# A change to a kernel

A Trainium2 kernel in Tile. Each change is traced through the code before it is run; then its result is given, and at the end why.

## The inputs

From the reference program:

~~~python
D_MODEL = 1024
BATCH = 1
SEQ = 256
DEPTH = 1
D_MIX = D_MODEL
POOL_WIDTH = D_MIX // 4
POOL_WINDOWS = (2, 4, 8, 16)
N_POOL_GROUPS = len(POOL_WINDOWS)
POOL_GROUP_DIM = POOL_WIDTH // N_POOL_GROUPS
SSD_WIDTH = D_MIX - POOL_WIDTH
SSD_HEAD_DIM = 64
SSD_HEADS = SSD_WIDTH // SSD_HEAD_DIM
SSD_GROUPS = 4
SSD_HEADS_PER_GROUP = SSD_HEADS // SSD_GROUPS
SSD_STATE = 128
SSD_CONV = 4
SSD_CHUNK = 128
SSD_CONV_DIM = SSD_WIDTH + 2 * SSD_GROUPS * SSD_STATE
IN_PROJ_DIM = POOL_WIDTH + SSD_WIDTH + SSD_CONV_DIM + SSD_HEADS
N_EXPERT_GROUPS = 4
EXPERTS_PER_GROUP = 8
N_EXPERTS = N_EXPERT_GROUPS * EXPERTS_PER_GROUP
TOP_K = 2
EXPERT_FF = 512
MOE_BLOCK = 128
NORM_EPS = 1e-6
MEM_LEN = 256
MLA_NOPE = 128
MLA_ROPE = 64
MLA_V = 128
MLA_HEADS = D_MODEL // MLA_V
MLA_KV_RANK = 256
GLA_HEADS = 4
GLA_DK = D_MODEL // 2 // GLA_HEADS
GLA_DV = D_MODEL // GLA_HEADS
GLA_GATE_RANK = 16
GLA_GATE_NORMALIZER = 16.0
GLA_CHUNK = 64
MEM_HEADS = 4
MEM_DQK = 64
N_BRANCHES = 3
def setup_inputs(seed=0):
    out = dict(first_inputs(seed))
    for name, value in second_inputs(seed + 1).items():
        if name != "x":
            out[name + "_2"] = value
    return out
def setup_inputs(seed=0):
    import zlib
    import numpy as np
    out = dict(_drawn_inputs(seed))
    spreads = {}
    factors = {'conv_b': 2.973,
     'b_group': 8.0,
     'b_router': 3.723,
     'g_mix_2': 3.92,
     'b_gate_2': 27.073,
     'g_ckv_2': 32.594,
     'g_q_nope_2': 35.291,
     'g_k_nope_2': 38.649,
     'g_q_rope_2': 53.38,
     'g_k_rope_2': 47.509,
     'b_gla_gate_2': 25.459,
     'g_gla_out_2': 72.471,
     'g_mem_2': 28.91,
     'g_q_mem_2': 28.091,
     'g_k_mem_2': 22.442,
     'g_ffn_2': 12.485}
    for name, (base, spread) in spreads.items():
        noise = np.random.default_rng([zlib.crc32(name.encode()), seed]).standard_normal(out[name].shape)
        drawn = base * np.exp(spread * noise) if base else spread * noise
        out[name] = __import__('jax').numpy.asarray(drawn.astype(out[name].dtype))
    for name, factor in factors.items():
        out[name] = (out[name] * factor).astype(out[name].dtype)
    return out
~~~

## The kernel

This version passes the check below. Parts that the changes do not touch are left out, as marked.

~~~python
from collections import deque
from contextlib import ExitStack
import numpy as np
import concourse.bass as bass
import concourse.tile as tile
from concourse import mybir
F32 = mybir.dt.float32
F32R = mybir.dt.float32r
I32 = mybir.dt.int32
AF = mybir.ActivationFunctionType
OP = mybir.AluOpType
AX = mybir.AxisListType
T = 256
D = 1024
# ... lines 15 to 17 left out
COLS = {}
# ... lines 19 to 37 left out
class Loader:
# ... lines 39 to 42 left out
    def add(self, *loads, xb=False, cond=False):
        for f in loads:
            self.ready.append([])
            self.plan.append((f, xb, cond, self.ready[-1]))
        self.pump()
    def pump(self):
        i = 0
        while i < len(self.plan) and self.free:
            f, xb, cond, got = self.plan[i]
            fit = [t for t in self.free if (xb or t.shape[1] == RING) and (not cond or t.name in self.written)]
            if not fit or (cond and not self.known):
# ... lines 54 to 56 left out
                continue
# ... lines 58 to 62 left out
            got.append(t)
    def next(self):
        return self.ready.popleft()[0]
# ... lines 66 to 71 left out
class Kern:
# ... lines 73 to 78 left out
    def name(self, s):
        self.uid += 1
        return f"{s}{self.uid}"
    def load(self, src, n):
        return lambda t: self.nc.sync.dma_start(out=t[:, :n], in_=src)
    def pst(self, tag):
        p = self.psmm if tag == "mm" and self.psmm else self.ps
        return p.tile([128, 512], F32, tag="bank", name=self.name(tag))
    def split(self, hi, lo, src, pool=False):
        self.nc.scalar.activation(hi, src, AF.Copy)
        if pool:
            self.nc.gpsimd.tensor_tensor(out=lo, in0=src, in1=hi.bitcast(F32), op=OP.subtract)
        else:
            self.nc.vector.tensor_tensor(out=lo, in0=src, in1=hi.bitcast(F32), op=OP.subtract)
# ... lines 93 to 95 left out
        return self.rsqrt(pool, v, n)
    def rsqrt(self, pool, v, n):
        nc = self.nc
        i = pool.tile([128, n], I32, tag=f"rq_i{n}", name=self.name("rqi"))
        nc.vector.tensor_scalar(i, v.bitcast(I32), 1, None, op0=OP.arith_shift_right)
        y = pool.tile([128, n], F32, tag=self.name("rqy"), bufs=1, name=self.name("rqy"))
        nc.vector.tensor_scalar(y.bitcast(I32), i, -1, 0x5F3759DF, op0=OP.mult, op1=OP.add)
        w = pool.tile([128, n], F32, tag=f"rq_w{n}", name=self.name("rqw"))
# ... lines 104 to 109 stand in the diff
        return y
    def col(self, name, i=0, n=1):
        o, _ = COLS[name]
        return self.pk[:, o + i:o + i + n]
    def row(self, name):
        o, w = ROWS[name]
        return self.rows[:, o:o + w]
    def keep(self, out, src, n, base, sign):
        self.nc.gpsimd.affine_select(out=out, in_=src, pattern=[[sign, n]], compare_op=OP.is_ge, fill=0.0,
                                     base=base, channel_multiplier=-sign)
    def unit(self, v, c0, w):
        k = v.shape[1]
        hi = self.sp.tile([128, 512], F32R, tag="whi", name=self.name("whi"))
        lo = self.sp.tile([128, 512], F32R, tag="wlo", name=self.name("wlo"))
        hv = hi[:, :k * w].rearrange("p (k n) -> p k n", n=w)
        lv = lo[:, :k * w].rearrange("p (k n) -> p k n", n=w)
# ... lines 126 to 130 left out
    def mm_feat(self, out, v, c0, w, xh, xl):
        nc = self.nc
        K = xh.shape[1]
# ... lines 134 to 140 left out
    def mm_tok(self, out, v, c0, w, xh, xl, start=True, stop=True):
        nc = self.nc
        K = xh.shape[1]
        for k in range(K):
            hv, lv = self.unit(v[:, k:k + 1], c0, w)
            f, l = start and k == 0, stop and k == K - 1
            for t in range(2):
                s = slice(t * 128, t * 128 + 128)
# ... lines 149 to 154 left out
    def pst2(self, tag, w):
        return [self.pst(tag)[:, :w] for _ in range(2)]
    def bcast_rows(self, y):
        p = self.pst("aux")
        for t in range(2):
            self.nc.tensor.matmul(p[:, t * 128:t * 128 + 128],
                                  y[:, t:t + 1].to_broadcast([128, 128]), self.ident,
                                  start=True, stop=True)
        return p
    def phase_a(self, lp, ctx):
        nc, tc, a, ld = self.nc, self.tc, self.a, self.ld
        sb = ctx.enter_context(tc.tile_pool(name="pa", bufs=1, side="right"))
        wk = ctx.enter_context(tc.tile_pool(name="pawk", bufs=1, side="right"))
# ... lines 168 to 178 left out
        for i, n in enumerate((524, 512, 512, 512, 512, 256)):
            ld.add(self.load(a["w_in"][:, off:off + 8 * n], 8 * n), xb=n <= 512)
            off += 8 * n
            if i == 0:
                nc.sync.dma_start(out=self.cst, in_=a["cst"])
                nc.sync.dma_start(out=self.rows, in_=a["rows"].to_broadcast([128, NROW]))
# ... lines 185 to 216 left out
        for t in range(2):
            nc.tensor.matmul(ss[:, t:t + 1], sq[:, 0, t * 128:t * 128 + 128], self.ones, start=True, stop=True)
        r1 = self.rsqrt_cols(wk, ss[:, 0:2], 2, 1.0 / D)
        mod = lp.tile([128, 48], F32, name="mod")
        adaps = {}
        def ada_part(p, q):
# ... lines 223 to 226 left out
            ch = ld.next()
# ... lines 228 to 231 left out
            for kk in range(nk):
                k = nk * q_ + kk
                for c in range(4):
                    self.last = nc.tensor.matmul(ps[32 * c:32 * c + 32, :],
                                                 sc[:, k:k + 1].to_broadcast([128, 32]),
# ... lines 237 to 244 left out
            else:
                nc.scalar.activation(st, ps, AF.Copy)
            tp = self.pst("aux")[:, :nb * 128]
            for j in range(nb):
                nc.tensor.transpose(tp[:, j * 128:j * 128 + 128], st[:, j * 128:j * 128 + 128],
                                    self.ident)
            m = p * 16 if p else 8 * (q == 1)
            o = COLS["b_ada"][0] + m
            nc.vector.tensor_tensor(
                out=mod[:, m:m + 4 * nb].rearrange("p (c j) -> p c j", j=nb),
# ... lines 255 to 262 left out
        nc.vector.tensor_tensor(out=xn, in0=xT,
                                in1=r1p[:, None, :T].to_broadcast([128, KT, T]), op=OP.mult)
        ada_part(0, 1)
        scp = lp.tile([128, 16], F32, name="scp")
        nc.vector.tensor_scalar(scp[:, 0:8], mod[:, 8:16], 1.0, None, op0=OP.add)
# ... lines 268 to 278 left out
        def conv(ps, blk, pool=False):
# ... lines 280 to 282 left out
            for s, j in ((1, 2), (2, 1), (3, 0)):
                if pool:
                    w = w1p.tile([128, T], F32, tag="cvt", name=self.name("cvw"))
                    nc.scalar.activation(w[:, s:], ps[:, :T - s], AF.Copy, scale=cw(j))
# ... lines 287 to 293 left out
        ch0 = ld.next()
# ... lines 295 to 303 left out
        for m in range(4):
            if m > 1:
                ada_part(0, m)
            if m == 3:
                hh = self.act.tile([128, KT, T], F32R, tag="hh", name="hh")
                hl = self.act.tile([128, KT, T], F32R, tag="hl", name="hl")
                for k in range(KT):
                    nc.vector.tensor_scalar(xn[:, k], xn[:, k], scp[:, k:k + 1], mod[:, k:k + 1],
                                            op0=OP.mult, op1=OP.add)
                    self.split(hh[:, k], hl[:, k], xn[:, k], pool=k % 3 == 2)
            nc.scalar.activation(xbc[:, 6 + m], feat(ch, 12 + 128 * m, h0h, h0l), AF.Copy)
# ... lines 315 to 327 left out
        for g, w in enumerate((2, 4, 8, 16)):
            nc.gpsimd.memset(band[:, g], 1.0 / w)
            nc.vector.reciprocal(band[:, g, 0:w], self.iota1[:, 0:w])
            for o, n in ((0, 256), (256, 128)):
# ... lines 332 to 334 left out
                nc.gpsimd.tensor_tensor(out=r[:, 0:128], in0=r[:, 0:128], in1=self.ident, op=OP.subtract)
        psr, psd = self.pst("mm"), self.pst("aux")
        for q in range(2):
            for o, c0, n in ((psr, 12, 512), (psd, 0, 12)):
                for i in range(4):
                    k = 4 * q + i
                    nc.tensor.matmul(o[32 * i:32 * i + 32, 0:n], mod[:, k:k + 1].to_broadcast([128, 32]),
                                     ch[:, k, c0:c0 + n], start=q == 0, stop=q == 1)
        shr = wk.tile([128, 524], F32, name="shr")
        nc.scalar.activation(shr[:, 0:512], psr, AF.Copy, scale=1.0 / 32)
        nc.vector.tensor_scalar(shr[:, 512:524], psd[:, 0:12], 1.0 / 32, None, op0=OP.mult)
        psh = self.pst("aux")
        for m in range(5):
            n = min(128, 524 - 128 * m)
            nc.tensor.matmul(psh[0:n, m:m + 1], shr[:, 128 * m:128 * m + n], self.ones, start=True, stop=True)
# ... lines 350 to 358 left out
        ch0 = ld.next()
# ... lines 360 to 363 left out
        for t in range(2):
            nc.tensor.transpose(ptd[:, t * 12:t * 12 + 12], dts[:, t * 128:t * 128 + 128],
                                self.ident[0:12, 0:12])
        sm = lambda n: s1p.tile([128, 24], F32, name=self.name(n))
        v = sm("dtv")
        nc.vector.tensor_tensor(out=v.rearrange("p (t h) -> p t h", h=12),
                                in0=ptd[:, 0:24].rearrange("p (t h) -> p t h", h=12),
                                in1=self.row("dt_bias")[:, None, :].to_broadcast([128, 2, 12]),
# ... lines 372 to 392 left out
        nc.vector.scalar_tensor_tensor(
            dta.rearrange("p (t h) -> p t h", h=12), dt.rearrange("p (t h) -> p t h", h=12), -1.0,
            ae[:, None, :].to_broadcast([128, 2, 12]), op0=OP.mult, op1=OP.mult)
# ... lines 396 to 402 left out
        for t in range(2):
            nc.tensor.transpose(pct[0:12, t * 128:t * 128 + 128], acs[:, t * 12:t * 12 + 12],
                                self.ident)
# ... lines 406 to 413 left out
        nc.vector.tensor_copy(sel, self.ident[0:12, 0:12])
# ... lines 415 to 422 left out
        for g in range(4):
            pc = self.pst("aux")
            nc.tensor.matmul(pc[:, 0:256], xbc[:, 6 + g, 0:128], xbc[:, 10 + g], start=True, stop=True)
            nc.tensor.matmul(pc[:, 256:384], xbc[:, 6 + g, 128:256], xbc[:, 10 + g, 128:256],
                             start=True, stop=True)
            nc.vector.tensor_tensor(out=cb[:, g], in0=pc[:, 0:384], in1=msk, op=OP.mult)
        xdt = s2p.tile([128, 2, 768], F32, name="xdt")
        def xblock(m, v, c0):
            conv(feat(v, c0), m)
            pt = self.pst("aux")
            for t in range(2):
                nc.tensor.transpose(pt[:, t * 128:t * 128 + 128],
                                    xbc[:, m, t * 128:t * 128 + 128], self.ident)
            nc.vector.tensor_tensor(
# ... lines 437 to 439 left out
                .to_broadcast([128, 2, 2, 64]), op=OP.mult)
        ch0 = ld.next()
# ... lines 442 to 447 left out
        ch0 = ld.next()
# ... lines 449 to 452 left out
        for t in range(2):
            nc.scalar.activation(u_tok[:, t], pu[t], AF.Copy)
# ... lines 455 to 460 left out
        def heads(b):
            ms = []
            for hi_ in range(2):
# ... lines 464 to 466 left out
                for i in range(2):
                    nc.tensor.matmul(pr[:, 0:384], sel[:, h:h + 1].to_broadcast([12, 128]),
                                     acsr[i], start=i == 0, stop=i == 1)
                sg = w1p.tile([128, 384], F32, tag="sg", name=self.name("sg"))
                nc.vector.tensor_scalar(sg[:, 0:256], pr[:, 0:256], acs[:, h:h + 1], 0.0,
                                        op0=OP.subtract, op1=OP.min)
                nc.vector.tensor_scalar(sg[:, 256:384], pr[:, 256:384], acs[:, 12 + h:13 + h], 0.0,
                                        op0=OP.subtract, op1=OP.min)
# ... lines 475 to 477 left out
                ms.append(m_)
# ... lines 479 to 497 left out
        z0, z1 = ld.next(), None
        for m in range(6):
# ... lines 500 to 504 left out
            elif m == 3:
                ld.give(z0)
                adas(7)
                z1 = ld.next()
# ... lines 509 to 526 left out
        for b in range(2):
# ... lines 528 to 535 left out
            nc.scalar.activation(pl_, pp[:, :256], AF.Copy)
# ... lines 537 to 539 left out
        for b in range(6):
            pb = self.pst("aux")
            for t in range(2):
                for q in range(2):
                    g = t * 4 + (2 * b + q) // 3
                    nc.tensor.matmul(pb[q * 64:q * 64 + 64, t * 128:t * 128 + 128],
                                     rg[:, g:g + 1].to_broadcast([128, 64]), self.ident,
# ... lines 547 to 553 left out
        nc.vector.tensor_scalar(scp[:, 8:16], mod[:, 32:40], 1.0, None, op0=OP.add)
        wr = self.col("wr", 0, 288).rearrange("p (k n) -> p k n", n=36)
        wrs = sb.tile([128, KT, 36], F32, name="wrs")
        nc.vector.tensor_tensor(out=wrs, in0=wr, in1=scp[:, 8:16, None].to_broadcast([128, KT, 36]), op=OP.mult)
        pb = self.pst("aux")
        for k in range(KT):
            nc.tensor.matmul(pb[:, 0:36], mod[:, 24 + k:25 + k].to_broadcast([128, 128]), wr[:, k],
# ... lines 561 to 570 left out
        for m in range(KT):
            if m % 4 == 0:
                ch0 = ld.next()
# ... lines 574 to 577 left out
            nc.vector.scalar_tensor_tensor(x1T[:, m], ps[:, :T], mod[:, 16 + m:17 + m],
# ... lines 579 to 588 left out
        for t in range(2):
            self.last = nc.tensor.matmul(ss[:, t:t + 1], sq1[:, t * 128:t * 128 + 128], self.ones, start=True,
                                         stop=True)
        self.r2 = r2 = self.rsqrt_cols(lp, ss[:, 0:2], 2, 1.0 / D)
        self.L = L = lp.tile([128, 2, 36], F32, name="L")
        for t in range(2):
            nc.vector.scalar_tensor_tensor(L[:, t], pl_[:, t * 36:t * 36 + 36], r2[:, t:t + 1], br,
                                           op0=OP.mult, op1=OP.add)
        self.x1T, self.mod, self.scp = x1T, mod, scp
    def routing(self, sb, wk):
        nc, tc = self.nc, self.tc
# ... lines 600 to 651 stand in the diff
            nc.tensor.matmul(pk[:, n:2 * n], self.onesq, M[:, 0], start=True, stop=False)
            self.rank = nc.tensor.matmul(pk[:, n:2 * n], self.stri, M[:, 1], start=False, stop=True)
            self.last = nc.vector.scalar_tensor_tensor(
# ... lines 655 to 673 stand in the diff
        MT = wk.tile([128, 512], F32, tag="hT", name="MT")[0:32, 0:T]
        nc.scalar.activation(MT, pm[0:32, 0:256], AF.Copy)
        ic = sb.tile([32, 2], F32, name="ic")
        nc.vector.tensor_copy(ic[:, 0:1], self.pidx[0:32])
        nc.vector.tensor_copy(ic[:, 1:2], pc[0:32, 0:1])
        kc = sb.tile([32, 1], F32, name="kc")
        nc.vector.scalar_tensor_tensor(kc, ic[:, 1:2], 32.0, ic[:, 0:1], op0=OP.mult, op1=OP.subtract)
        kr = sb.tile([32, 32], F32, name="kr")
        nc.vector.scalar_tensor_tensor(kr, pc[0:32, 32:64], 32.0, self.iota[0:32, 0:32], op0=OP.mult,
                                       op1=OP.subtract)
        nc.vector.tensor_scalar(kr, kr, kc, None, op0=OP.is_gt)
        rk = sb.tile([32, 1], F32, name="rk")
        nc.vector.tensor_reduce(rk, kr[:, 4:32], axis=AX.X, op=OP.add)
# ... lines 687 to 689 left out
        yield
# ... lines 691 to 700 left out
        yield
        ranks(self.R, Mp, 32)
        ov = sb.tile([1, 32], F32, name="ov")
        nc.vector.tensor_tensor(out=ov, in0=pm[0:1, 96:128], in1=self.slots, op=OP.subtract)
        o2 = sb.tile([1, 16], F32, name="o2")
        nc.vector.tensor_reduce(o2, ov.rearrange("p (a b) -> p a b", b=2), axis=AX.X, op=OP.max)
        nc.vector.tensor_scalar(self.idc[:, 64:80], o2, 0.0, None, op0=OP.max)
        nc.vector.tensor_reduce(ov[:, 0:1], ov, axis=AX.X, op=OP.max)
        nc.vector.tensor_scalar(self.idc[:, 80:81], ov[:, 0:1], 0.0, None, op0=OP.max)
        s1 = lambda n: sb.tile([128, 2], F32, name=self.name(n))
        ge = sb.tile([128, 2, 4], F32, name="ge")
        nc.vector.tensor_tensor(out=ge, in0=gl, in1=gm[:, :, None].to_broadcast([128, 2, 4]), op=OP.subtract)
# ... lines 713 to 723 stand in the diff
        nc.vector.tensor_scalar(q, q, 2.0, None, op0=OP.mult)
# ... lines 725 to 737 stand in the diff
            nc.tensor.transpose(pm[0:32, t * 128:t * 128 + 128], Gu[:, t], self.ident)
        GT = wk.tile([128, 512], F32, tag="hT", name="GT")[0:32, 0:T]
        nc.scalar.activation(GT, pm[0:32, 0:256], AF.Copy)
        yield
        pm = self.pst("aux")
        for t in range(2):
            nc.tensor.matmul(pm[:, t * 32:t * 32 + 32], GT[:, t * 128:t * 128 + 128], P, start=True, stop=True)
        nc.vector.tensor_copy(self.G.rearrange("p t e -> p (t e)"), pm[:, 0:64])
# ... lines 746 to 769 left out
    def moe_start(self):
        self.moe = [[self.psm.tile([128, 512], F32, name=f"moe{t}{h}") for h in range(2)] for t in range(2)]
        for h in range(2):
            for t in range(2):
                for j in range(4):
                    self.nc.tensor.matmul(self.moe[t][h][:, j * 128:j * 128 + 128],
                                          self.x1T[:, h * 4 + j, t * 128:t * 128 + 128], self.ident,
                                          start=j == 0, stop=False)
    def phase_b(self, ctx):
        nc, tc, a, ld = self.nc, self.tc, self.a, self.ld
        xb = ctx.enter_context(tc.tile_pool(name="xb3p", bufs=1, side="right", reuse_waits="tile"))
        self.short.append(xb.tile([128, 4096], F32, name="xb4"))
        ld.give(self.short[-1])
        wk = ctx.enter_context(tc.tile_pool(name="pbwk", bufs=2, side="right", reuse_waits="tile"))
        crt = ctx.enter_context(ExitStack())
        rt = self.routing(crt.enter_context(tc.tile_pool(name="rt", bufs=1, reuse_waits="tile")), wk)
        next(rt)
# ... lines 787 to 789 left out
        def gather(xs, oh):
            n = oh.shape[2]
            per = 512 // n
            for j in range(0, KT, per):
                p = pt()
                for i in range(per):
                    k = j + i
                    for q in range(4):
                        src = self.h2h if q < 2 else self.h2l
                        nc.tensor.matmul(p[:, i * n:i * n + n], src[:, q % 2, k * 128:k * 128 + 128],
                                         oh[:, q % 2], start=q == 0, stop=q == 3)
                for i in range(per):
                    k = j + i
                    o, q = xs[:, :, k], p[:, i * n:i * n + n].rearrange("p (m n) -> p m n", n=128)
                    if k % 2:
                        nc.vector.tensor_scalar(o, q, self.sc2[:, k:k + 1], self.sh2[:, k:k + 1],
                                                op0=OP.mult, op1=OP.add)
# ... lines 807 to 818 stand in the diff
                        for i in range(4):
                            if side[i] in w:
                                r = slice(i * 32, i * 32 + 32)
                                nc.tensor.matmul(q[r, :], x[:, k, r], w[side[i]][:, h * 512:h * 512 + 512],
# ... lines 823 to 830 stand in the diff
            for t in range(2):
                nc.tensor.transpose(tr[:, t * 128:t * 128 + 128], oh[:, t].bitcast(F32), self.ident)
            for t in range(2):
                nc.tensor.matmul(tr[:, 256:256 + m], oh[:, t].bitcast(F32), self.G[:, t, first:first + m],
                                 start=t == 0, stop=t == 1)
            S = wk.tile([128, 256], F32R, tag="S", bufs=1, name=self.name("S"))
            nc.scalar.activation(S, tr[:, 0:256], AF.Copy)
            gs = wk.tile([128, 1], F32, tag="gs", name=self.name("gs"))
# ... lines 839 to 841 left out
            hT = wk.tile([128, 512], F32, tag="hT", name=self.name("hT"))
            tr = pt()
            for j in range(2):
                r = slice(j * 256, j * 256 + 256)
# ... lines 846 to 848 left out
                for i in range(2):
                    q = slice(j * 256 + i * 128, j * 256 + i * 128 + 128)
                    nc.tensor.transpose(tr[:, q], g[:, q], self.ident)
                nc.scalar.activation(hT[:, r], tr[:, r], AF.Copy)
            y = [pt(), pt()]
            for f in range(4):
                for cs in turns:
                    w = {c: w2.get(f, c) for c in cs}
                    for h in range(2):
                        for i in range(4):
                            if side[i] in w:
                                r = slice(i * 32, i * 32 + 32)
                                nc.tensor.matmul(y[h][r, :], hT[:, f * 128 + i * 32:f * 128 + i * 32 + 32],
# ... lines 862 to 865 left out
            for h in range(2):
                Y = wk.tile([128, 512], F32, tag="Y", name=self.name("Y"))
                nc.vector.scalar_tensor_tensor(Y, y[h], gs, self.g2row[:, h * 512:h * 512 + 512],
# ... lines 869 to 871 left out
                self.split(yh, yl, Y)
# ... lines 873 to 876 left out
        def spans(slots):
            ends = np.cumsum(slots).tolist()
            return [slice(e - n, e) for e, n in zip(ends, slots)]
        def onehot(oh, R, first, slots, io):
            for c, (r, n) in enumerate(zip(spans(slots), io)):
                w = r.stop - r.start
                nc.vector.tensor_tensor(out=oh[:, :, r], in0=n[:, None, 0:w].to_broadcast([128, 2, w]),
                                        in1=R[:, :, first + c, None].to_broadcast([128, 2, w]), op=OP.is_equal)
        class Ahead:
            def __init__(w, m, count):
                w.m, w.left, w.bufs = m, count * m, []
            def get(w, k, c):
                j = k // 2 * w.m + c
                while len(w.bufs) <= j // 2:
                    w.bufs.append(ld.next())
# ... lines 892 to 896 left out
        class Late:
            def __init__(w, name, first):
                w.name, w.first = name, first
            def get(w, k, c):
                e = nc.values_load(self.idc[0:1, w.first + c:w.first + c + 1],
                                   engines=[mybir.EngineType.Pool], min_val=0, max_val=31)
                r = slice(k % 2 * 1024, k % 2 * 1024 + 1024)
                nc.gpsimd.dma_start(out=spare, in_=self.expert_chunk(w.name, e, k // 2)[:, r])
                return spare
            def done(w, i):
                pass
# ... lines 908 to 910 left out
        tops = [max(-(-max(most[2 * j + c] - cap[2 * j + c], 0) // 64) for c in range(2)) for j in range(16)]
        xs = self.x1T.rearrange("p (m j) n -> p m (j n)", m=2)
        spare = xs[:, 1]
        xs = xs.rearrange("p m (k n) -> p m k n", n=128)
        def more(first, b):
            oh = wk.tile([128, 2, 2, 128], F32R, tag="oh", name=self.name("oh"))[:, :, 0]
            io = wk.tile([128, 512], F32, tag="Y", name=self.name("io"))
            io = [io[:, 64 * c:64 * c + 64] for c in range(2)]
# ... lines 919 to 925 stand in the diff
                for j, top in enumerate(tops):
                    if not top:
                        continue
                    n = nc.values_load(self.idc[0:1, 64 + j:65 + j], engines=ENG, min_val=0, max_val=T)
                    with ExitStack() as nest:
                        for b in range(top):
                            nest.enter_context(tc.If(n > 64 * b))
# ... lines 933 to 938 stand in the diff
                next(mn)
# ... lines 940 to 952 stand in the diff
                    rt if p == 0 else None, (lambda: next(mn, None)) if p > N - 3 else None)
            if p == N - 2:
                next(mn)
            if p == 0:
                for _ in rt:
                    pass
                crt.close()
# ... lines 960 to 969 left out
    def split_scaled(self, hi, lo, p, g):
        nc = self.nc
        nc.scalar.activation(hi, p, AF.Copy, scale=g)
        nc.vector.scalar_tensor_tensor(lo, p, g, hi.bitcast(F32), op0=OP.mult, op1=OP.subtract)
    def mem_norm(self, buf, wk):
# ... lines 975 to 980 left out
        yield
        ss = self.pst("aux")
        for t in range(2):
            nc.tensor.matmul(ss[:, t:t + 1], sq[:, 0, t * 128:t * 128 + 128], self.ones, start=True, stop=True)
        r = self.rsqrt_cols(wk, ss[:, 0:2], 2, 1.0 / D)
        yield
# ... lines 987 to 990 left out
        yield
# ... lines 992 to 996 left out
    def head_norm_T(self, pool, dst, src, g):
# ... lines 998 to 1005 left out
        for t in range(2):
            nc.vector.tensor_tensor(out=v[:, t], in0=v[:, t],
                                    in1=r[:, t * 4:t * 4 + 4, None].to_broadcast([128, 4, 64]), op=OP.mult)
            nc.vector.tensor_tensor(out=v[:, t], in0=v[:, t],
                                    in1=g[:, None, :].to_broadcast([128, 4, 64]), op=OP.mult)
        p = self.pst("aux")
        for b in range(2):
            for t in range(2):
                o = b * 256 + t * 128
                nc.tensor.transpose(p[:, o:o + 128], src[:, t, b * 128:b * 128 + 128], self.ident)
        nc.vector.tensor_copy(dst.rearrange("p b n -> p (b n)"), p)
    def mem_kv(self, sb, wk):
# ... lines 1018 to 1020 left out
        for m in range(3):
            w = 512 if m else 256
            p = self.pst2("mm", w)
            ch = ld.next()
            v = self.chunk(ch, 8, w)
            for j in range(2):
                k = slice(j * 4, j * 4 + 4)
                self.mm_tok(p, v[:, k], 0, w, self.mh[:, k], self.ml[:, k], start=j == 0, stop=j == 1)
                if m == 1 and j == 0:
                    yield
            ld.give(ch)
            for t in range(2):
                o = self.vm[:, t, 512 * m - 512:512 * m] if m else kt[:, t]
                nc.scalar.activation(o, p[t], AF.Copy)
        self.lo_pool = 4
        self.head_norm_T(wk, self.kmT, kt, self.row("g_k_mem"))
    def to_T(self, src, evac):
        for j in range(4):
            p = self.pst("aux")
            for i in range(2):
                for t in range(2):
                    k = 2 * j + i
                    self.nc.tensor.transpose(p[:, i * 256 + t * 128:i * 256 + t * 128 + 128],
                                             src[:, t, k * 128:k * 128 + 128], self.ident)
            for i in range(2):
                evac(2 * j + i, p[:, i * 256:i * 256 + 256])
    def transition(self, sb, wk):
# ... lines 1048 to 1052 left out
        for h in range(2):
            for t in range(2):
                r = slice(h * 512, h * 512 + 512)
# ... lines 1056 to 1068 left out
        for t in range(2):
            nc.vector.tensor_scalar(dm[:, t], self.ident, r[:, 2 + t:3 + t], None, op0=OP.mult)
        yield
# ... lines 1072 to 1083 left out
    def phase_c(self, sb, wk):
# ... lines 1085 to 1093 left out
        class Chunk:
            def __init__(c, n, k=8):
                c.t = ld.next()
# ... lines 1097 to 1116 left out
        for t in range(2):
            nc.scalar.activation(ck[:, t], p[t], AF.Copy)
# ... lines 1119 to 1127 left out
        def compressed_T():
            p = self.pst("aux")
            for k in range(2):
                for t in range(2):
                    nc.tensor.transpose(p[:, k * 256 + t * 128:k * 256 + t * 128 + 128],
                                        ck[:, t, k * 128:k * 128 + 128], self.ident)
                self.split_scaled(ch_[:, k], cl_[:, k], p[:, k * 256:k * 256 + 256], self.col("g_ckv", k))
        def rope(t, dst, src, n, tb):
            f = lambda i: tb[:, t, i][:, None, :].to_broadcast([128, n, 32])
            u = w1(n * 32).rearrange("p (n d) -> p n d", d=32)
            for o, (i1, i2, op) in enumerate(((0, 1, OP.subtract), (2, 3, OP.add))):
# ... lines 1139 to 1142 left out
        def rope_gains(g):
            gv = g.rearrange("p (a d) -> p a d", a=2)
            tb = wk.tile([128, 2, 4, 32], F32, tag="rtb", bufs=1, name=self.name("rtb"))
            for i, (tr, a_) in enumerate(((0, 0), (1, 1), (1, 0), (0, 1))):
                nc.vector.tensor_tensor(out=tb[:, :, i], in0=self.cs[:, tr],
                                        in1=gv[:, None, a_].to_broadcast([128, 2, 32]), op=OP.mult)
            return tb
        kpT = sb.tile([128, T], F32, name="kpT")
        def rope_key():
# ... lines 1152 to 1157 left out
            for t in range(2):
                nc.tensor.transpose(p[:, t * 128:t * 128 + 128], kp[:, t].rearrange("p a b -> p (a b)"),
                                    self.ident)
# ... lines 1161 to 1177 left out
        nc.vector.scalar_tensor_tensor(z, z, 0.0, e, op0=OP.min, op1=OP.subtract)
        for m in range(4):
            nc.vector.tensor_tensor_scan(B[:, m], self.onerow, z[:, m], 0.0, op0=OP.mult, op1=OP.add)
            nc.scalar.activation(kt[:, m], feat(c.v, 16 + 128 * m), AF.Copy)
# ... lines 1182 to 1186 left out
        nc.vector.tensor_tensor(out=hr, in0=B[:, :, 0], in1=ref, op=OP.subtract)
# ... lines 1188 to 1190 left out
        for j in range(2):
            p = tok(512)
            for t in range(2):
                nc.scalar.activation(v[:, t, j * 512:j * 512 + 512], p[t], AF.Copy)
# ... lines 1195 to 1207 left out
        def head_squares(p, c, ss, o, d=128):
            for h in range(512 // d):
                r, acc = slice(h * d, h * d + d), ss[:, o + h:o + h + 1]
# ... lines 1211 to 1214 left out
        for j in range(4):
            p = self.pst2("mm", 512)
            self.mm_tok(p, c.v, 512 * j, 512, ch_, cl_)
            for t in range(2):
                o = kn if j < 2 else vv
                nc.scalar.activation(o[:, t, (j % 2) * 512:(j % 2) * 512 + 512], p[t], AF.Copy)
# ... lines 1221 to 1223 left out
        def nope_scale(src, ssq):
            r = self.rsqrt_cols(wk, ssq, 16, 1.0 / 128)
            for t in range(2):
                for h in range(8):
                    s_ = src[:, t, h * 128:h * 128 + 128]
                    nc.vector.tensor_scalar(s_, s_, r[:, t * 8 + h:t * 8 + h + 1], None, op0=OP.mult)
        def nope_T(dst, src, g):
            self.to_T(src, lambda k, p: nc.scalar.activation(dst[:, k], p, AF.Copy, scale=g))
# ... lines 1232 to 1237 left out
        def gla_scaled(h):
            kx, qx = w1(), w1()
            kqx.append((kx, qx))
            nc.vector.tensor_scalar(kx, B[:, h], ref[:, h:h + 1], -640.0, op0=OP.subtract, op1=OP.max)
            nc.scalar.activation(kx, kx, AF.Exp, scale=-1.0 / 16)
            nc.vector.tensor_tensor(out=kx, in0=kx, in1=kt[:, h], op=OP.mult)
            nc.vector.tensor_scalar(qx, B[:, h], ref[:, h:h + 1], 640.0, op0=OP.subtract, op1=OP.min)
            nc.scalar.activation(qx, qx, AF.Exp, scale=1.0 / 16)
            nc.vector.tensor_tensor(out=qx, in0=qx, in1=qt[:, h], op=OP.mult)
        def gla_scores(h):
# ... lines 1248 to 1252 left out
            nc.scalar.activation(AT[:, h, 128:256], p[:, 128:256], AF.Copy)
            nc.vector.tensor_tensor(out=AT[:, h, 256:384], in0=p[:, 256:384], in1=self.tri, op=OP.mult)
        for m in range(4):
            nc.scalar.activation(qt[:, m], feat(c.v, 128 * m), AF.Copy, scale=128.0 ** -0.5)
# ... lines 1257 to 1264 left out
        def nope_queries(j):
            p = tok(512)
            for t in range(2):
                nc.scalar.activation(qn[:, t, j * 512:j * 512 + 512], p[t], AF.Copy)
# ... lines 1269 to 1344 left out
        def latent_head(h):
# ... lines 1346 to 1351 left out
            s_ = w2(384)
# ... lines 1353 to 1439 left out
        sb = self.fp
# ... lines 1441 to 1462 left out
        nc.vector.tensor_reduce(s2, ss, axis=AX.X, op=OP.add)
# ... lines 1464 to 1469 left out
        m = self.gsb.tile([128, 1], F32, name="gm")
        nc.vector.tensor_reduce(m, hr, axis=AX.X, op=OP.max)
# ... lines 1472 to 1530 left out
        wk = self.fwk
# ... lines 1532 to 1580 left out
    def run(self, ctx):
        nc, tc, a = self.nc, self.tc, self.a
        cp = ctx.enter_context(tc.tile_pool(name="consts", bufs=1))
# ... lines 1584 to 1593 left out
        self.desc = cst[:, 24:32]
# ... lines 1595 to 1602 left out
        self.ident = cp.tile([128, 128], F32, name="ident")
# ... lines 1604 to 1607 left out
        self.ones = cp.tile([128, 1], F32, name="ones")
# ... lines 1609 to 1613 left out
        self.g2row = cp.tile([128, D], F32, name="g2row")
# ... lines 1615 to 1627 left out
        with ExitStack() as c:
            lp = c.enter_context(tc.tile_pool(name="lp", bufs=1, side="right"))
            with ExitStack() as c2:
                self.open_psmm(c2)
                self.sp = c2.enter_context(tc.tile_pool(name="spa", bufs=4, side="right"))
# ... lines 1633 to 1639 left out
            self.sp = ctx.enter_context(tc.tile_pool(name="spc", bufs=4, reuse_waits="tile"))
# ... lines 1641 to 1643 left out
            sb = cc.enter_context(tc.tile_pool(name="pc", bufs=1, reuse_waits="tile"))
            wk = cc.enter_context(tc.tile_pool(name="pcwk", bufs=1, reuse_waits="tile"))
# ... lines 1646 to 1678 left out
def layout(i):
# ... lines 1680 to 1704 left out
    desc = np.broadcast_to(np.arange(8, 0, -1).astype(np.float32), (128, 8))
# ... lines 1706 to 1731 left out
    assert tuple(w.shape[1] for w in w2s) == W2S
# ... lines 1733 to 1772 left out
~~~

## The check

Each version is built for the chip and then run in the instruction-level simulator with its race detector on. The run must end, and the outputs must be finite and agree with the reference within bounds. A version can fail by a data race, a semaphore race, a deadlock, NaN or inf, wrong values, a read of memory that it has not written, or a refusal by the build. The simulator fills memory that was never written with NaN and refuses most reads of bytes that still belong to an earlier tile. Tile gives a tile its slot at its first write; tiles of one tag take their slots in the order in which the code first writes them, while other ready work may be reordered; a deadlock over slots is found when the kernel is built.

## Change 1, to the kernel above

~~~diff
--- before.py
+++ after.py
@@ -104,6 +104,11 @@
         nc.vector.tensor_scalar(w, v, -0.5, None, op0=OP.mult)
         t = pool.tile([128, n], F32, tag=f"rq_t{n}", name=self.name("rqt"))
         for _ in range(3):
+            if n == 2:
+                for c in (slice(0, 1), slice(1, 2)):
+                    nc.vector.scalar_tensor_tensor(t[:, c], y[:, c], w[:, c], y[:, c], op0=OP.mult, op1=OP.mult)
+                nc.vector.scalar_tensor_tensor(y, t, 1.5, y, op0=OP.add, op1=OP.mult)
+                continue
             nc.vector.tensor_tensor(out=t, in0=y, in1=y, op=OP.mult)
             nc.vector.tensor_tensor(out=t, in0=t, in1=w, op=OP.mult)
             nc.vector.scalar_tensor_tensor(y, t, 1.5, y, op0=OP.add, op1=OP.mult)
@@ -600,52 +605,59 @@
         x1T, mod, scp, L, r2 = self.x1T, self.mod, self.scp, self.L, self.r2
         self.h2h = self.act.tile([128, 2, D], F32R, tag="hh", name="h2h")
         self.h2l = self.act.tile([128, 2, D], F32R, tag="hl", name="h2l")
-        for t in range(2):
-            for j in range(2):
+        lows = []
+        for j in range(2):
+            for t in range(2):
                 pt = self.pst("mm")
                 for i in range(4):
                     k = j * 4 + i
                     nc.tensor.transpose(pt[:, i * 128:i * 128 + 128], x1T[:, k, t * 128:t * 128 + 128],
                                         self.ident)
                 s_ = slice(j * 512, j * 512 + 512)
-                tm = wk.tile([128, 512], F32, tag="Y", name=self.name("tm"))
+                tm = wk.tile([128, 512], F32, tag="hT" if j else "Y", name=self.name("tm"))
                 nc.scalar.activation(tm, pt, AF.Copy, scale=r2[:, t:t + 1])
                 nc.scalar.activation(self.h2h[:, t, s_], pt, AF.Copy, scale=r2[:, t:t + 1])
-                nc.gpsimd.tensor_tensor(out=self.h2l[:, t, s_], in0=tm, in1=self.h2h[:, t, s_].bitcast(F32),
-                                        op=OP.subtract)
+                lows.append((self.h2l[:, t, s_], tm, self.h2h[:, t, s_]))
         with tc.issue_after(self.last.ins):
             self.moe_start()
+            for j in range(2):
+                p = self.pst("aux")
+                for i in range(4):
+                    nc.tensor.matmul(p[:, i * 128:i * 128 + 128],
+                                     mod[:, 40 + j * 4 + i:41 + j * 4 + i].to_broadcast([128, 128]),
+                                     self.ident, start=True, stop=True)
+                nc.scalar.activation(self.g2row[:, j * 512:j * 512 + 512], p, AF.Copy)
         gl, el = L[:, :, 0:4], L[:, :, 4:36].rearrange("p t (g e) -> p t g e", e=8)
-        def first_max(x, shape, d):
-            tile_ = lambda sh, n: sb.tile([128] + list(sh), F32, name=self.name(n))
-            n = shape[-1]
-            bc = lambda v: v[..., None].to_broadcast([128] + list(shape))
-            m = tile_(shape[:-1], "m")
+        def first_max(x, n, d):
+            tile_ = lambda sh, s: sb.tile([128, 2] + sh, F32, name=self.name(s))
+            bc = lambda v: v[:, :, None].to_broadcast([128, 2, n])
+            d = d[:, None, :].to_broadcast([128, 2, n])
+            m = tile_([], "m")
             nc.vector.tensor_reduce(m, x, axis=AX.X, op=OP.max)
-            o = tile_(shape, "oh")
+            o = tile_([n], "oh")
             nc.vector.tensor_tensor(out=o, in0=x, in1=bc(m), op=OP.is_equal)
             nc.vector.tensor_tensor(out=o, in0=o, in1=d, op=OP.mult)
-            k = tile_(shape[:-1], "k")
+            k = tile_([], "k")
             nc.vector.tensor_reduce(k, o, axis=AX.X, op=OP.max)
             nc.vector.tensor_tensor(out=o, in0=o, in1=bc(k), op=OP.is_equal)
             return o, m
-        d8 = self.desc[:, None, None, 0:8].to_broadcast([128, 2, 4, 8])
-        oh1, v1 = first_max(el, (2, 4, 8), d8)
-        wi2 = sb.tile([128, 2, 4, 8], F32, name="wi2")
-        nc.vector.scalar_tensor_tensor(wi2, oh1, -3.0e38, el, op0=OP.mult, op1=OP.add)
-        oh2, v2 = first_max(wi2, (2, 4, 8), d8)
-        ohg, gm = first_max(gl, (2, 4), self.desc[:, None, 4:8].to_broadcast([128, 2, 4]))
+        ohg, gm = first_max(gl, 4, self.desc[:, 4:8])
         ob = ohg[:, :, :, None].to_broadcast([128, 2, 4, 8])
+        eg = sb.tile([128, 2, 4, 8], F32, name="eg")
+        nc.vector.tensor_tensor(out=eg, in0=el, in1=ob, op=OP.mult)
+        e8 = sb.tile([128, 2, 8], F32, name="e8")
+        nc.vector.tensor_reduce(e8, eg.rearrange("p t g e -> p t e g"), axis=AX.X, op=OP.add)
+        oh1, v1 = first_max(e8, 8, self.desc)
+        nc.vector.scalar_tensor_tensor(e8, oh1, -3.0e38, e8, op0=OP.mult, op1=OP.add)
+        oh2, v2 = first_max(e8, 8, self.desc)
         M = sb.tile([128, 2, 32], F32, name="M")
         Mg = M.rearrange("p t (g e) -> p t g e", e=8)
-        nc.vector.tensor_tensor(out=Mg, in0=oh1, in1=oh2, op=OP.add)
-        nc.vector.tensor_tensor(out=Mg, in0=Mg, in1=ob, op=OP.mult)
-        pc = self.pst("aux")
-        for t in range(2):
-            nc.tensor.matmul(pc[0:32, 0:1], M[:, t], self.ones, start=t == 0, stop=t == 1)
-        for t in range(2):
-            nc.tensor.matmul(pc[0:32, 32:64], self.ones.to_broadcast([128, 32]), M[:, t], start=t == 0,
-                             stop=t == 1)
+        nc.vector.tensor_tensor(out=e8, in0=oh1, in1=oh2, op=OP.add)
+        found = nc.vector.tensor_tensor(out=Mg, in0=e8[:, :, None, :].to_broadcast([128, 2, 4, 8]), in1=ob,
+                                        op=OP.mult)
+        with tc.issue_after(found.ins):
+            for lo, tm, hi in lows[:2]:
+                nc.vector.tensor_tensor(out=lo, in0=tm, in1=hi.bitcast(F32), op=OP.subtract)
         def ranks(R, M, n):
             pk = self.pst("aux")
             nc.tensor.matmul(pk[:, 0:n], self.stri, M[:, 0], start=True, stop=True)
@@ -655,19 +667,20 @@
                 R, pk[:, 0:2 * n].rearrange("p (t e) -> p t e", e=n), 1.0, M, op0=OP.add, op1=OP.mult)
         self.R0 = sb.tile([128, 2, 4], F32, name="R0")
         ranks(self.R0, M[:, :, 0:4], 4)
-        for j in range(2):
-            p = self.pst("aux")
-            with tc.issue_after(self.rank.ins):
-                for i in range(4):
-                    nc.tensor.matmul(p[:, i * 128:i * 128 + 128],
-                                     mod[:, 40 + j * 4 + i:41 + j * 4 + i].to_broadcast([128, 128]),
-                                     self.ident, start=True, stop=True)
-            nc.scalar.activation(self.g2row[:, j * 512:j * 512 + 512], p, AF.Copy)
         behind = ExitStack()
         behind.enter_context(tc.issue_after(self.last.ins))
         nc.vector.tensor_copy(self.sh2, mod[:, 24:32])
         nc.vector.tensor_copy(self.sc2, scp[:, 8:16])
         yield
+        for lo, tm, hi in lows[2:]:
+            nc.vector.tensor_tensor(out=lo, in0=tm, in1=hi.bitcast(F32), op=OP.subtract)
+        yield
+        pc = self.pst("aux")
+        for t in range(2):
+            nc.tensor.matmul(pc[0:32, 0:1], M[:, t], self.ones, start=t == 0, stop=t == 1)
+        for t in range(2):
+            nc.tensor.matmul(pc[0:32, 32:64], self.ones.to_broadcast([128, 32]), M[:, t], start=t == 0,
+                             stop=t == 1)
         pm = self.pst("aux")
         for t in range(2):
             nc.tensor.transpose(pm[0:32, t * 128:t * 128 + 128], M[:, t], self.ident)
@@ -713,11 +726,8 @@
         nc.scalar.activation(ge, ge, AF.Exp)
         pg_ = s1("pg")
         nc.vector.tensor_reduce(pg_, ge, axis=AX.X, op=OP.add)
-        d12 = sb.tile([128, 2, 4], F32, name="d12")
-        nc.vector.tensor_tensor(out=d12, in0=v2, in1=v1, op=OP.subtract)
-        nc.vector.tensor_tensor(out=d12, in0=d12, in1=ohg, op=OP.mult)
         dv = s1("dv")
-        nc.vector.tensor_reduce(dv, d12, axis=AX.X, op=OP.add)
+        nc.vector.tensor_tensor(out=dv, in0=v2, in1=v1, op=OP.subtract)
         nc.scalar.activation(dv, dv, AF.Exp)
         q = s1("q")
         nc.vector.scalar_tensor_tensor(q, dv, 1.0, pg_, op0=OP.add, op1=OP.mult)
@@ -725,13 +735,14 @@
         nc.vector.reciprocal(q, q)
         q2 = s1("q2")
         nc.vector.tensor_tensor(out=q2, in0=q, in1=dv, op=OP.mult)
-        gt = wi2
+        gt = e8
         for t in range(2):
             nc.vector.tensor_scalar(gt[:, t], oh1[:, t], q[:, t:t + 1], None, op0=OP.mult)
             nc.vector.scalar_tensor_tensor(gt[:, t], oh2[:, t], q2[:, t:t + 1], gt[:, t],
                                            op0=OP.mult, op1=OP.add)
         Gu = self.G
-        nc.vector.tensor_tensor(out=Gu.rearrange("p t (g e) -> p t g e", e=8), in0=ob, in1=gt, op=OP.mult)
+        nc.vector.tensor_tensor(out=Gu.rearrange("p t (g e) -> p t g e", e=8),
+                                in0=gt[:, :, None, :].to_broadcast([128, 2, 4, 8]), in1=ob, op=OP.mult)
         yield
         pm = self.pst("aux")
         for t in range(2):
@@ -807,12 +818,15 @@
                     else:
                         nc.scalar.activation(o, q, AF.Identity, scale=self.sc2[:, k:k + 1],
                                              bias=self.sh2[:, k:k + 1])
+                yield
         def experts(first, x, oh, slots, w13, w2, last=False, step=None, between=None, turns=None):
             m = len(slots)
             side = [c for c in range(m) for _ in range(slots[c] // 32)]
             turns = turns or (tuple(range(m)),)
             pa, pb = pt(), pt()
             for k in range(KT):
+                if step:
+                    next(step, None)
                 for cs in turns:
                     w = {c: w13.get(k, c) for c in cs}
                     for h, q in ((0, pa), (1, pb)):
@@ -823,8 +837,6 @@
                                                  start=k == 0, stop=k == KT - 1)
                 if k % 2:
                     w13.done(k // 2)
-                if step and k > 1:
-                    next(step, None)
             if between:
                 between()
             tr = pt()
@@ -919,7 +931,8 @@
             for c in range(2):
                 nc.vector.tensor_scalar(io[c], self.iota1[:, 0:64], float(cap[first + c] + 64 * b), None, op0=OP.add)
             onehot(oh, self.R, first, (64, 64), io)
-            gather(xs[:, 0:1], oh)
+            for _ in gather(xs[:, 0:1], oh):
+                pass
             experts(first, xs[:, 0], oh, (64, 64), Late("w13", first), Late("w2", first), turns=((0,), (1,)))
         def overflow(anyone):
             with tc.If(anyone > 0):
@@ -933,6 +946,12 @@
                             more(2 * j, b)
         oh = None
         N = len(PASSES)
+        def first(rt):
+            next(ga)
+            next(rt)
+            for _ in rt:
+                next(ga, None)
+                yield
         for p, slots in enumerate(PASSES):
             if p == N - 2:
                 mn = self.mem_norm(ld.next(), wk)
@@ -940,13 +959,18 @@
             if p == N - 1:
                 self.fw = self.x1T.rearrange("p k n -> p (k n)")[:, D:]
                 nc.sync.dma_start(out=self.fw, in_=a["final_row"].to_broadcast([128, D]))
+            if p == 0:
+                rt = first(rt)
             if p % 2 == 0:
                 oh = wk.tile([128, 2, 2, 128], F32R, tag="oh", name=self.name("oh"))
                 both = range(p, min(p + 2, N))
                 for q in both:
                     onehot(oh[:, :, q - p], self.R if p else self.R0, FIRST[q], PASSES[q], [self.iota1] * 4)
                 n = len(both)
-                gather(xs[:, 0:n], oh[:, :, 0:n].rearrange("p t e s -> p t (e s)"))
+                ga = gather(xs[:, 0:n], oh[:, :, 0:n].rearrange("p t e s -> p t (e s)"))
+                if p:
+                    for _ in ga:
+                        pass
             q = p % 2
             m = len(slots)
             experts(FIRST[p], xs[:, q], oh[:, :, q], slots, Ahead(m, 4), Ahead(m, 2), p == N - 1,
~~~

### Trace

1. The diff in order.
 - `rsqrt`: for `n == 2`, two `scalar_tensor_tensor` calls per trip on [128,1] columns replace two `tensor_tensor` calls on `t`.
 - `routing` top: loops swapped to j outer; `tm` uses tag "Y" for j=0 and "hT" for j=1; the `h2l` subtract moves from Pool to Vector and is deferred in `lows`.
 - The `g2row` matmuls ("aux" banks) move up beside `moe_start`.
 - `first_max` is narrowed to [128,2,n]; new tiles `eg`, `e8`; `wi2` and `d12` go.
 - `pc` moves behind two yields; `lows[2:]` sits between them.
 - Gate tail: `dv`, `gt = e8`, and the broadcast into `Gu`.
 - `gather` yields per bank; `experts` steps before every k; the new wrapper `first(rt)` interleaves the two; `more` drains `gather`.

2. `rsqrt`. `scalar_tensor_tensor(t[:, c], y[:, c], w[:, c], y[:, c], mult, mult)` gives (y·w)·y, with w = -0.5·v. The old result was (y·y)·w, so only rounding differs. The scalar is an fp32 [128,1] column, which the Trainium skill's Vector page allows as a per-partition operand. Both columns of `t` are written (slices 0:1 and 1:2) before `y = (t+1.5)·y` reads them. `continue` skips only the old body. Same values.

3. `lows` and tag slots; `wk` has `bufs=2`. First writes: Y(j0,t0), Y(j0,t1), hT(j1,t0), hT(j1,t1). Both slots of "hT" stay held until `lows[2:]` reads them. Does `MT`, the third "hT", block on something later? In code order `for lo, tm, hi in lows[2:]` comes before a yield, and `MT` is written after it. The subtracts need only `tm`, `h2h` and `h2l`, none of which depends on `MT`. No slot cycle. "Y" is released by `lows[:2]`, long before the expert `Y` tiles.

4. The subtract on Vector takes F32 and bitcast F32 into F32R, the form that `split` uses. `found.ins` is an instruction handle of the kind `self.last.ins` is for a Vector call in `ranks`. The edge goes from `found` to later Vector instructions, and `found` does not need `h2l`; the graph stays acyclic.

5. `g2row`. Its matmuls read `mod[:, 40..47]`, used before at about the same place. Each 128-column matmul has `start=True` and nothing accumulates across them, so clearing the bank's bits is harmless. The two banks are evacuated by ScalarE at once. `self.rank` is no longer read in this hunk. The readers of `g2row` in `experts` come later.

6. Selection. `first_max(gl, 4, self.desc[:, 4:8])`: weights 4,3,2,1, all positive, so the first maximum wins and masked zeros never equal k. `m` and `k` are [128,2], `o` is [128,2,4]. `eg` = `el`·`ob` keeps one group; the reduce over `"p t e g"` sums one value and three zeros, which is exact. It writes [128,2,8], matching `e8`. For n=8, `self.desc` is cst[:,24:32], width 8.

7. In-place use of `e8`: `v1` and `oh1` are separate tiles before `e8` becomes `oh1·-3e38 + e8`; `oh2` and `v2` read that; then `e8 = oh1+oh2`; then `Mg` = broadcast `e8`·`ob`. -3e38 plus a logit is finite. Old `M` was (oh1+oh2)·ob over per-group maxima, so the chosen group's entries are identical. Later `gt = e8` is rewritten only after `M` was formed; `gt[:, t]` and `oh1[:, t]` are both [128,8]. `dv = v2 - v1` is what the old mask-and-sum extracted. `Gu` broadcasts [128,2,1,8] to [128,2,4,8], three free dims as before. Values agree.

8. `pc`. Is it read before it is written? Writes come right after the second yield, reads at `ic` and `kr` after `MT`, in the same segment. The two groups in the bank close one after the other, so the second `start` destroys no open sum, and the first group's data survive.

9. The wrapper, p=0. The outer code has already run routing to its first yield, with `sh2`, `sc2`, `R0` and `lows[:2]` emitted. `rt = first(rt)` captures the old generator as a parameter; its body first runs inside `experts`, when `ga` is bound. Concatenated n is 256, so per = 2 and there are four groups: k 0-1, 2-3, 4-5, 6-7.
 - k=0 step: `next(ga)` emits k 0-1, reading `h2l` columns 0:256, written by `lows[:2]` (0:512). `next(rt)` emits `lows[2:]` (512:1024). The loop runs the pc/MT segment, then group 2-3. Expert matmuls for k=0 follow.
 - k=1 step: next segment, then group 4-5, whose columns 512:768 are now written.
 - k=2 step: the `ranks(self.R…)` segment, then group 6-7.
 - k=7: groups long emitted; `next(ga, None)` and `next(step, None)` tolerate exhaustion.

10. Could routing end before group 6-7? After the second yield the printed yields are after `rk`, before `ranks(self.R`, after `Gu` and after `GT`: at least four loop trips, three needed. Every k is written before its expert read, and p=1's `xs[:, 1]` is filled by the same `ga`.

11. `xs` aliases `x1T`. `moe_start` and the routing transposes read `x1T` and are emitted before the first gather evacuation, so Tile tracks write-after-read. Phase A precedes too.

12. PSUM slots. `moe` holds four banks, leaving at most four for the rest. `pa, pb = pt(), pt()` precedes the step, but slots come at first write, so the k=0 step's gather, `pc` and `pm` banks precede `pa`. From k=1: `pa` and `pb` held, plus a `pm` from the second segment that stays live until `ov`. Group 4-5 takes a fourth bank, evacuated by `tensor_scalar` and `activation` without needing `pm` or `pk`; `pk` then takes that bank. Peak four on the printed lines, equal to the old pa+pb+pm+pk. The definition of `pt` and lines 691 to 700 are left out, so a further bank held there cannot be counted.

13. Could Vector order make that wait circular? Evacuation of group 4-5 needs matmuls on `h2l`, `h2h` and `oh`, all emitted earlier. `ov` needs `pm`; `ranks` needs `Mp`. No backward edge.

14. `step` moving from k>1 to k≥0 makes routing finish earlier; `self.G` is consumed after the k loop, so its last write stays ahead. `for _ in rt` drains the wrapper and hence the old generator before `crt.close()`. For p=2 and on, `if p: for _ in ga: pass` completes the gather first; `more` does likewise. The name `first` shadows nothing, because every other use is a parameter.

15. Weighing. Space shrinks in `rt` (`oh1`, `oh2` and `wi2` narrowed, `d12` gone) and no tag is added in `wk`. The riskiest access is the gather of k 4-7 reading `h2l` columns 512:1024, closed by `next(rt)` in `first` emitting `lows[2:]` before groups 4-5 and 6-7. Residual doubt lies with PSUM slots around left-out lines. A pass is forecast.

Verdict before the run: it passes the check (chance of passing: 83 in 100).

### Result

The version passed the check.

## Why change 1 passed

A near version read memory that it had not written, or went out of bounds:

~~~text
RuntimeError: Attempt to read data for sbuf tensor G_83 (id: 20) accessed memory that's uninitialized
~~~

From that version to this one:

~~~diff
--- before.py
+++ after.py
@@ -950,9 +950,7 @@
             next(ga)
             next(rt)
-            for _ in ga:
+            for _ in rt:
+                next(ga, None)
                 yield
-                yield
-            yield
-            yield from rt
         for p, slots in enumerate(PASSES):
             if p == N - 2:
~~~

The weakest place is when `self.G` is filled, because `experts` reads `self.G[:, t, first:first + m]` right after its k loop. `for _ in rt:` with `next(ga, None)` and one `yield` keeps it right. Every one of the eight `next(step, None)` calls advances routing until it ends.

By the printed yields, the k=0, 1, 2 and 3 steps stop after `rk`, before `ranks(self.R, Mp, 32)`, after `Gu` and after `GT`. The k=4 step emits the copy into `self.G`, three steps before the loop ends. The same trips emit gather groups 2-3, 4-5 and 6-7 at k=0, 1 and 2.

The near version looped over `ga`, whose three remaining groups cost two yields each, then yielded once more. That used seven of the eight steps. `yield from rt` began at k=7 and advanced only to the yield after `rk`. The matmul reading `self.G` was therefore traced before any write to it, which fits the message's uninitialized `G_83`. The drain `for _ in rt` runs only after `experts` returns. The deciding rule, that a read must follow its write in the code, comes from the message and the code.

On a chip. No chip run of this version is shown, and a pass in the simulator leaves that open.

The trace in hindsight. The forecast was right. Step 9's walk with the yields that step 10 lists places the write of `self.G`; step 10's "at least four loop trips" is a lower bound, used there only to show that the gather finishes. Step 14 reached the real risk, "its last write stays ahead", but gave no count: the write falls in the k=4 step. Step 15 ranked the `h2l` columns as riskiest; the near version also ran `next(rt)` before groups 4-5 and 6-7, so its run does not test that choice.

Step 15's "`wi2` narrowed" is false: `wi2` held 64 values per partition and is replaced by `e8` with 16 plus `eg` with 64; the tiles printed for routing still shrink overall.

Step 12's bank count and step 14's "every other use is a parameter" rested partly on left-out lines. The result settles the slot doubt for the build.

To carry over. When generators are interleaved under a fixed number of steps, count the yields each step consumes and confirm that the last write of each generator is emitted before its first reader, not merely drained later.
